# A change to a kernel

A Trainium2 kernel in Tile. Each change is traced through the code before it is run; then its result is given, and at the end why.

## The inputs

From the reference program:

~~~python
D_MODEL = 1024
BATCH = 1
SEQ = 128
DEPTH = 2
DEC_BATCH = 1
DEC_SEQ = 256
PAST_LEN = 128
GRID_W = 64
D_FF = 2816
S5_WIDTH = 512
S5_GROUP = 16
S5_GROUPS = S5_WIDTH // S5_GROUP
S5_STATE = 64
CONV_WIDTH = 256
CONV_K = 31
SG_WIDTH = 256
SG_CHUNK = 128
SG_HEADS = 4
SG_HEAD_DIM = SG_WIDTH // SG_HEADS
N_BRANCH = 3
IN_COLS = S5_WIDTH + 2 * CONV_WIDTH + 2 * SG_WIDTH
N_MOD = 9
EPS = 1e-6
kernel_name = 'hybrid_s5_conv_sgmlp_diffusion_step'
_first_inputs = setup_inputs
_narrow_inputs = setup_inputs
~~~

The reference program's inputs, by name, type and shape:

~~~text
x_prompt: float32 [1, 128, 1024]
x_sample: float32 [1, 256, 1024]
state_ssm: float32 [1, 2, 2, 32, 64, 2]
c: float32 [1, 1024]
c_ctx: float32 [1024]
w_mod: float32 [2, 1024, 9216]
b_mod: float32 [2, 9216]
norm_g: float32 [2, 3, 1024]
ffn_w1: float32 [2, 2, 1024, 5632]
ffn_w2: float32 [2, 2, 2816, 1024]
w_in: float32 [2, 1024, 1536]
w_gate: float32 [2, 1024, 3072]
b_gate: float32 [2, 3072]
s5_a_re: float32 [2, 2, 32, 64]
s5_a_im: float32 [2, 2, 32, 64]
s5_log_dt: float32 [2, 2, 32]
s5_b_re: float32 [2, 2, 32, 64, 16]
s5_b_im: float32 [2, 2, 32, 64, 16]
s5_c_re: float32 [2, 2, 32, 16, 64]
s5_c_im: float32 [2, 2, 32, 16, 64]
s5_d: float32 [2, 512]
s5_w_glu: float32 [2, 512, 512]
w_br_a: float32 [2, 512, 1024]
conv_w: float32 [2, 31, 256]
conv_b: float32 [2, 256]
conv_ln_g: float32 [2, 256]
conv_ln_b: float32 [2, 256]
w_br_b: float32 [2, 256, 1024]
sg_ln_g: float32 [2, 256]
sg_ln_b: float32 [2, 256]
sg_w: float32 [2, 4, 128, 128]
sg_b: float32 [2, 4, 128]
w_br_c: float32 [2, 256, 1024]
w_out: float32 [2, 1024, 1024]
final_g: float32 [1024]
~~~

## The kernel

This version passes the check below. Parts that the changes do not touch are left out, as marked.

~~~python
import math
from collections import deque
from functools import partial
from contextlib import ExitStack, nullcontext
import concourse.bass as bass
import concourse.tile as tile
from concourse import mybir
from concourse._compat import with_exitstack
from concourse.masks import make_identity
F32 = mybir.dt.float32
F32R = mybir.dt.float32r
I32 = mybir.dt.int32
AF = mybir.ActivationFunctionType
ALU = mybir.AluOpType
PSUM = bass.MemoryType.PSUM
DRAM = bass.MemoryType.DRAM
P = 128
DEPTH = 2
D = 1024
KD = D // P
NCTX = 128
NLAT = 256
NT = NCTX + NLAT
NX = NT + 2
SEGS = ((0, 0, NCTX), (1, NCTX, NT))
GRID_W = 64
DFF = 2816
FT = DFF // P
CHUNKS = ((0, 8), (8, 16), (16, 22))
NMOD = 9
EPS = 1e-6
G = 32
H = 16
PS = 64
TC = 8
CC = NCTX // TC
CL = NLAT // TC
NCH = CC + CL
EC = CC + 1
EL = CL + 1
NE = EC + EL
CONV_K = 31
PADW = CONV_K // 2
CW = NT + 3 * PADW
CO = CW - 2 * PADW
WU = 1024
MG = 2048
TWO_PI = 2.0 * math.pi
GELU_A = 0.044715
GELU_S = 2.0 * math.sqrt(2.0 / math.pi)
@with_exitstack
def hybrid_step(ctx: ExitStack, tc: tile.TileContext, I, pos_r, pos_c, y_prompt, y_sample, new_state):
# ... lines 53 to 55 left out
    cst = ctx.enter_context(tc.tile_pool(name="cst", bufs=1))
    wrp = ctx.enter_context(tc.tile_pool(name="wrp", bufs=3))
    whp = ctx.enter_context(tc.tile_pool(name="whp", bufs=3))
    hp = ctx.enter_context(tc.tile_pool(name="hp", bufs=1))
    ap_ = ctx.enter_context(tc.tile_pool(name="ap", bufs=8))
    tp = ctx.enter_context(tc.tile_pool(name="tp", bufs=2))
    mx = ctx.enter_context(tc.tile_pool(name="mx", bufs=1))
    sp = ctx.enter_context(tc.tile_pool(name="sp", bufs=1))
    ps_mm = ctx.enter_context(tc.tile_pool(name="ps_mm", bufs=4, space=PSUM))
    ps_ax = ctx.enter_context(tc.tile_pool(name="ps_ax", bufs=2, space=PSUM))
    ps_tb = ctx.enter_context(tc.tile_pool(name="ps_tb", bufs=2, space=PSUM))
    drm = ctx.enter_context(tc.tile_pool(name="drm", bufs=1, space=DRAM))
    def mm_bank():
        return ps_mm.tile([P, 512], F32, tag="mm", name="mm")
    def ax_bank():
        return ps_ax.tile([P, 512], F32, tag="ax", name="ax")
    def tb_bank():
        return ps_tb.tile([P, 512], F32, tag="tb", name="tb")
    def tmp(name, n=NT):
        if n <= 16:
            return tp.tile([P, n], F32, tag="tiny", name=name, bufs=8)
        return tp.tile([P, n], F32, tag="t", name=name, bufs=11)
    def c4(shape, name):
        return sp.tile(shape, F32, tag="c4", name=name, bufs=5)
    def c3(shape, name):
        return sp.tile(shape, F32, tag="c3", name=name, bufs=5)
    def c2(shape, name):
        return sp.tile(shape, F32, tag="c2", name=name, bufs=7)
    def m6(shape, name, dt=F32):
        return mx.tile(shape, dt, tag="m6", name=name, bufs=4)
    def s1(shape, name):
        return sp.tile(shape, F32, tag="s1", name=name, bufs=7)
    def tt(out, a, b, op, eng=None):
        (eng or dve).tensor_tensor(out, a, b, op=op)
    def mul(out, a, b, eng=None):
        tt(out, a, b, ALU.mult, eng)
    def add(out, a, b, eng=None):
        tt(out, a, b, ALU.add, eng)
    def sub(out, a, b, eng=None):
        tt(out, a, b, ALU.subtract, eng)
    def ts_(out, a, s1, s2=None, op0=ALU.mult, op1=None):
        if s2 is None:
            dve.tensor_scalar(out, a, s1, None, op0=op0)
        else:
            dve.tensor_scalar(out, a, s1, s2, op0=op0, op1=op1)
    def stt(out, a, s, b, op0=ALU.mult, op1=ALU.add):
        dve.scalar_tensor_tensor(out, a, s, b, op0=op0, op1=op1)
    def split(full, hi, lo):
        act.activation(hi, full, AF.Copy)
        sub(lo, full, hi.bitcast(F32))
    ident = cst.tile([P, P], F32, tag="ident", name="ident")
    make_identity(nc, ident)
    ones = cst.tile([P, P], F32, tag="ones", name="ones")
    pool.memset(ones, 1.0)
    eps_t = cst.tile([P, 1], F32, tag="eps", name="eps_t")
    pool.memset(eps_t, EPS)
    def transpose(out, in_, rows):
        pe.transpose(out, in_, ident[:rows, :rows])
    early = {"on": True}
    def ahead():
        return nullcontext() if early["on"] else tc.high_priority()
    def wraw(src, kt, ncol):
        raw = wrp.tile([P, WU], F32, tag="wr", name="wr")
        with ahead():
            nc.sync.dma_start(
                raw[:, : kt * ncol].rearrange("p (k c) -> p k c", c=ncol),
                src.rearrange("(k p) c -> p k c", p=P),
            )
        return raw
    def emit_unit(src):
        kt, ncol = src.shape[0] // P, src.shape[1]
        raw = wraw(src, kt, ncol)
        n = kt * ncol
        hi = whp.tile([P, WU], F32R, tag="wh", name="wh")
        lo = whp.tile([P, WU], F32R, tag="wl", name="wl")
        with ahead():
            split(raw[:, :n], hi[:, :n], lo[:, :n])
        return (
            hi[:, :n].rearrange("p (k c) -> p k c", c=ncol),
            lo[:, :n].rearrange("p (k c) -> p k c", c=ncol),
        )
    LOOK = 2
# ... lines 138 to 140 left out
    def prefetch(i):
        while len(ready) <= min(i, len(seq) - 1):
            ready.append(emit_unit(seq[len(ready)]))
    def next_unit(src):
        i = state["i"]
        state["i"] = i + 1
        assert str(seq[i]) == str(src), (i, seq[i], src)
        prefetch(i + LOOK)
        u = ready[i]
        ready[i] = None
        return u
    def proj_srcs(srcs):
        n = srcs[0].shape[0] // P
        return [s[k0 * P : k1 * P, :] for k0, k1 in kparts(n) for s in srcs]
    def mm3(out, w, x, k, cols, first, last):
        wh, wl = w
        xh, xl = x
        pe.matmul(out, wh[:, k, cols], xh, start=first, stop=False)
        pe.matmul(out, wh[:, k, cols], xl, start=False, stop=False)
        pe.matmul(out, wl[:, k, cols], xh, start=False, stop=last)
        for _ in range(3):
            if small:
                small.popleft()()
    small = deque()
    def flush():
        while small:
            small.popleft()()
    def mcols(m):
        return slice(m * P, (m + 1) * P)
    tracks = []
    def track(gen, rate, start=0):
        tracks.append([gen, rate, -start * rate])
    def tick():
        flush()
        for t in list(tracks):
            t[2] += t[1]
            while t[2] >= 1.0:
                t[2] -= 1.0
                try:
                    next(t[0])
                except StopIteration:
                    tracks.remove(t)
                    break
    def drain():
        for t in tracks:
            for _ in t[0]:
                pass
        tracks.clear()
    def kparts(n):
        return [(k, min(k + 4, n)) for k in range(0, n, 4)]
    def proj(srcs, xs, nt=NT, kfirst=False):
        n = srcs[0].shape[0] // P
        out = [(mm_bank(), mm_bank()) for _ in srcs]
        for k0, k1 in kparts(n):
            for s, o in zip(srcs, out):
                u = next_unit(s[k0 * P : k1 * P, :])
                if kfirst:
                    order = [(k, m) for k in range(k0, k1) for m in range(2)]
                else:
                    order = [(k, m) for m in range(2) for k in range(k0, k1)]
                for k, m in order:
                    mm3(o[m][:, :nt], u, xs[k], k - k0, mcols(m), k == 0, k == n - 1)
                tick()
        return out if len(srcs) > 1 else out[0]
    x = [cst.tile([P, NT], F32, tag=f"x{k}", name=f"x{k}") for k in range(KD)]
    tok = {}
    def load_tokens():
        posr = tmp("posr", 4 * (NLAT // GRID_W)).rearrange("p (k r) -> p k r", k=4)
        posc = tmp("posc", 4 * GRID_W).rearrange("p (k c) -> p k c", k=4)
        raws = []
        for t in range(3):
            raw = c4([P, D], "xraw")
            src = I["x_prompt"][0] if t == 0 else I["x_sample"][0, (t - 1) * P : t * P, :]
            nc.sync.dma_start(raw, src)
            raws.append(raw)
        nc.scalar.dma_start(posr, pos_r)
        nc.scalar.dma_start(posc, pos_c)
        tok["x"] = raws, posr, posc
    def tokens(k):
        raws, posr, posc = tok["x"]
        b = mm_bank()
        for t in range(3):
            transpose(b[:, t * P : (t + 1) * P], raws[t][:, k * P : (k + 1) * P], P)
        act.activation(x[k][:, :NCTX], b[:, :NCTX], AF.Copy)
        xv = x[k][:, NCTX:].rearrange("p (r c) -> p r c", c=GRID_W)
        bv = b[:, NCTX:NT].rearrange("p (r c) -> p r c", c=GRID_W)
        nr = NLAT // GRID_W
        if k < 4:
            pv = posr[:, k, :].unsqueeze(2).to_broadcast([P, nr, GRID_W])
        else:
            pv = posc[:, k - 4, :].unsqueeze(1).to_broadcast([P, nr, GRID_W])
        add(xv, bv, pv)
    pv_t = []
    bm_t = []
    def vector_rows(l, q):
        rows = tmp("rows", P)
        rows2 = tmp("rowsb", P)[:76, :]
        q.dma_start(rows2[0:72, :], I["b_mod"][l].rearrange("(k p) -> k p", p=P))
        q.dma_start(rows2[72:74, :], I["sg_ln_g"][l].rearrange("(k p) -> k p", p=P))
        q.dma_start(rows2[74:76, :], I["sg_ln_b"][l].rearrange("(k p) -> k p", p=P))
        r0 = 0
        for nm, pat in (
            ("norm_g", "i (k p) -> (i k) p"),
            ("b_gate", "(k p) -> k p"),
            ("s5_d", "(k p) -> k p"),
            ("conv_b", "(k p) -> k p"),
            ("conv_ln_g", "(k p) -> k p"),
            ("conv_ln_b", "(k p) -> k p"),
            ("conv_w", "t (k p) -> (t k) p"),
            ("final_g", "(k p) -> k p"),
        ):
            src = (I[nm] if nm == "final_g" else I[nm][l]).rearrange(pat, p=P)
            q.dma_start(rows[r0 : r0 + src.shape[0], :], src)
            r0 += src.shape[0]
        return rows, rows2
    def load_vectors(l, rows, rows2):
        b = ax_bank()
        transpose(b[:, :P], rows, P)
        pv = cst.tile([P, P], F32, tag=f"pv{l}", name=f"pv{l}")
        act.activation(pv, b[:, :P], AF.Copy)
        pv_t.append(pv)
        b = ax_bank()
        transpose(b[:, :76], rows2, 76)
        bm = cst.tile([P, 76], F32, tag=f"bm{l}", name=f"bm{l}")
        act.activation(bm, b[:, :76], AF.Copy)
        bm_t.append(bm)
    def svec(l, i):
        return bm_t[l][:, 72 + i : 73 + i]
    silu_c = cst.tile([P, KD, 32], F32, tag="silu_c", name="silu_c")
    def cond_rows():
        pool.memset(silu_c, 0.0)
        crow = tmp("crow", P)[:16, :]
        nc.scalar.dma_start(crow[0:8, :], I["c_ctx"].rearrange("(k p) -> k p", p=P))
        nc.scalar.dma_start(crow[8:16, :], I["c"][0].rearrange("(k p) -> k p", p=P))
        return crow
    def load_cond(crow):
        b = ax_bank()
        transpose(b[:, :16], crow, 16)
        for s in range(2):
            act.activation(silu_c[:, :, s], b[:, 8 * s : 8 * s + 8], AF.Silu)
    mod_t = [cst.tile([P, 72, 2], F32, tag=f"mod{l}", name=f"mod{l}") for l in range(DEPTH)]
    sc_t = [[cst.tile([P, KD, 2], F32, tag=f"sc{l}{i}", name=f"sc{l}{i}") for i in range(3)] for l in range(DEPTH)]
    gt_t = [[cst.tile([P, KD, 2], F32, tag=f"gt{l}{i}", name=f"gt{l}{i}") for i in range(3)] for l in range(DEPTH)]
    def mod_group(l, q):
        half = isinstance(q, tuple)
        if half:
            c0 = q[1] * 512
            starts = [c0, c0 + 256, D + c0, D + c0 + 256]
            parts = [I["w_mod"][l][:, :MG].rearrange("r (a b c) -> r a b c", a=2, b=2)[:, :, q[1], :]]
        else:
            n = min(MG, NMOD * D - q * MG)
            starts = [q * MG + i * n // 4 for i in range(4)]
            parts = [I["w_mod"][l][:, q * MG + c : q * MG + c + WU] for c in range(0, n, WU)]
        w = WU * len(parts) // 4
        nb = w // P
        def load(k):
            raws = []
            for src in parts:
                raw = c4([P, WU], "modw") if half and k > 3 else m6([P, WU], "modw")
                dst = raw.rearrange("p (a c) -> p a c", a=2) if half else raw
                with ahead():
                    nc.sync.dma_start(dst, src[k * P : (k + 1) * P])
                raws.append(raw)
            return raws
        if half:
            loaded = [load(k) for k in range(KD)]
            yield
        b = ax_bank()
        for k in range(KD):
            raws = loaded[k] if half else load(k)
            for s in range(4):
                i, c = divmod(s * w, WU)
                pe.matmul(
                    b[32 * s : 32 * s + 32, :w],
                    silu_c[:, k, :],
                    raws[i][:, c : c + w],
                    start=(k == 0),
                    stop=(k == KD - 1),
                    skip_group_check=True,
                )
            yield
        ev = sp.tile([P, 512], F32, tag="c2", name="modev", bufs=7)
        act.activation(ev[:, :w], b[:, :w], AF.Copy)
        yield
        b2 = ax_bank()
        for j in range(nb):
            transpose(b2[:, j * P : (j + 1) * P], ev[:, j * P : (j + 1) * P], P)
        src = b2[:, :w].rearrange("p (b s r) -> p b s r", s=4, r=32)
        for s, c0 in enumerate(starts):
            j0 = c0 // P
            bias = bm_t[l][:, j0 : j0 + nb].unsqueeze(2).to_broadcast([P, nb, 2])
            add(mod_t[l][:, j0 : j0 + nb, :], src[:, :, s, 0:2], bias)
    pick = cst.tile([P, 2, 32], F32, tag="pick", name="pick")
    pool.memset(pick, 0.0)
    for s_ in range(2):
        pool.memset(pick[:, s_, s_ : s_ + 1], 1.0)
    def mod_wide(l, c0, n=WU):
        acc = [c4([P, WU], f"macc{s}") for s in range(2)]
        for k in range(KD):
            raw = m6([P, WU], "modw")
            with ahead():
                nc.sync.dma_start(raw, I["w_mod"][l][k * P : (k + 1) * P, c0 : c0 + WU])
            for s in range(2):
                if k == 0:
                    act.activation(acc[s], raw, AF.Copy, scale=silu_c[:, k, s : s + 1])
                else:
                    stt(acc[s], raw, silu_c[:, k, s : s + 1], acc[s])
                yield
        w = WU // 4
        b = ax_bank()
        for s in range(4):
            for i in range(2):
                pe.matmul(
                    b[32 * s : 32 * s + 32, :w],
                    pick[:, i, :],
                    acc[i][:, s * w : (s + 1) * w],
                    start=(i == 0),
                    stop=(i == 1),
                    skip_group_check=True,
                )
        yield
        mod_out(l, b, [c0 + s * w for s in range(4)], w)
        yield
    def mod_out(l, b, starts, w):
        nb = w // P
        ev = sp.tile([P, 512], F32, tag="c2", name="modev", bufs=7)
        act.activation(ev[:, :w], b[:, :w], AF.Copy)
        b2 = ax_bank()
        for j in range(nb):
            transpose(b2[:, j * P : (j + 1) * P], ev[:, j * P : (j + 1) * P], P)
        src = b2[:, :w].rearrange("p (b s r) -> p b s r", s=4, r=32)
        for s, c0 in enumerate(starts):
            j0 = c0 // P
            bias = bm_t[l][:, j0 : j0 + nb].unsqueeze(2).to_broadcast([P, nb, 2])
            add(mod_t[l][:, j0 : j0 + nb, :], src[:, :, s, 0:2], bias)
    def mod_vec(l, i):
        return mod_t[l][:, 8 * i : 8 * i + 8, :]
    def norm_scale(l, i, k0=0, k1=KD):
        g = pv_t[l][:, 8 * i + k0 : 8 * i + k1].unsqueeze(2).to_broadcast([P, k1 - k0, 2])
        stt(sc_t[l][i][:, k0:k1, :], mod_vec(l, 3 * i + 1)[:, k0:k1, :], 1.0, g, op0=ALU.add, op1=ALU.mult)
    def gate_scale(l, i):
        ts_(gt_t[l][i], mod_vec(l, 3 * i + 2), 1.0 if i == 1 else 0.5)
    class Stats:
        def __init__(self):
            self.acc = None
            self.std = tmp("std", 4)
            self.loaded = False
        def on(self, m):
            sq = tmp("sq")
            act.activation(sq, x[m], AF.Square)
            if m == 0:
                self.acc = sq
            elif m < KD - 1:
                nacc = tmp("sqacc") if m == 1 else self.acc
                add(nacc, self.acc, sq)
                self.acc = nacc
            else:
                self.last = sq
            if m == 4 and not self.loaded:
                self.preload(sq)
        def preload(self, t):
            act.activation(self.std[:, 3:4], t[:, 0:1], AF.Sqrt, bias=eps_t)
            self.loaded = True
        def finish(self, b):
            cs = [slice(t * P, (t + 1) * P) for t in range(3)]
            for t in range(3):
                pe.matmul(b[:, t : t + 1], self.acc[:, cs[t]], ones[:, 0:1], start=True, stop=False)
                pe.matmul(b[:, t : t + 1], self.last[:, cs[t]], ones[:, 0:1], start=False, stop=True)
            act.activation(self.std[:, :3], b[:, :3], AF.Sqrt, bias=eps_t, scale=1.0 / D)
            self.rstd = tmp("rstd", 4)
            dve.reciprocal(self.rstd, self.std)
    def diag_rows(cols):
        dg = tmp("diag")
        for t in range(3):
            ts_(dg[:, t * P : (t + 1) * P], ident, cols[:, t : t + 1])
        return dg
    def bcast_diag(dg):
        b = ax_bank()
        pe.matmul(b[:, :NT], ones, dg, start=True, stop=True)
        return b
    class Lead:
        def __init__(self, l, i):
            self.sh = mod_vec(l, 3 * i)
            self.sc = sc_t[l][i]
            self.st = Stats()
            self.xs = []
            self.hs = []
        def raw(self):
            k = len(self.xs)
            hi = ap_.tile([P, NX], F32R, tag="ah", name="xh")
            lo = ap_.tile([P, NX], F32R, tag="al", name="xl")
            dve.tensor_copy(hi[:, NT:], self.sh[:, k, :])
            sub(lo[:, NT:], self.sh[:, k, :], hi[:, NT:].bitcast(F32))
            for s, a, e in SEGS:
                act.activation(hi[:, a:e], x[k][:, a:e], AF.Copy, scale=self.sc[:, k, s : s + 1])
                stt(
                    lo[:, a:e], x[k][:, a:e], self.sc[:, k, s : s + 1], hi[:, a:e].bitcast(F32),
                    op0=ALU.mult, op1=ALU.subtract,
                )
            self.xs.append((hi, lo))
        def steps(self):
            self.st.finish(ax_bank())
            dg = diag_rows(self.st.rstd)
            yield
            b = bcast_diag(dg)
            rb = tmp("rb")
            act.activation(rb, b[:, :NT], AF.Copy)
            self.rb = rb
            yield
            for k in range(KD):
                if k == 4:
                    yield
                t = tmp("nt")
                hi = hp.tile([P, NT], F32R, tag=f"hh{k}", name=f"hh{k}")
                lo = hp.tile([P, NT], F32R, tag=f"hl{k}", name=f"hl{k}")
                mul(t, x[k], rb)
                for s, a, e in SEGS:
                    sc, sh = self.sc[:, k, s : s + 1], self.sh[:, k, s : s + 1]
                    if k % 2:
                        ts_(t[:, a:e], t[:, a:e], sc, sh, op0=ALU.mult, op1=ALU.add)
                    else:
                        act.activation(t[:, a:e], t[:, a:e], AF.Identity, scale=sc, bias=sh)
                split(t, hi, lo)
                self.hs.append((hi, lo))
            yield
        def start(self):
            track(self.steps(), 1.0)
        def proj(self, src):
            return proj([src], self.xs, NX, True)
        def result(self, b):
            t = tmp("ld")
            s = tmp("lds", 2)
            with tc.high_priority():
                mul(t, b[:, :NT], self.rb)
                act.activation(s, b[:, NT:NX], AF.Copy)
            return t, s
    class First:
        def __init__(self):
            self.st = Stats()
            self.hs = []
        def root(self):
            self.st.finish(ax_bank())
            self.dg = diag_rows(self.st.rstd)
        def scale(self):
            b = bcast_diag(self.dg)
            self.xr = []
            for k in range(KD):
                t = ap_.tile([P, NX], F32, tag="al", name="xr")[:, :NT]
                mul(t, b[:, :NT], x[k])
                self.xr.append(t)
        def half(self, k0):
            sh, sc = mod_vec(0, 0), sc_t[0][0]
            def low(k):
                hi, lo = self.hs[k]
                sub(lo, self.xr[k], hi.bitcast(F32))
            for k in range(k0, k0 + 4):
                t = self.xr[k]
                hi = hp.tile([P, NT], F32R, tag=f"hh{k}", name=f"hh{k}")
                lo = hp.tile([P, NT], F32R, tag=f"hl{k}", name=f"hl{k}")
                for s, a, e in SEGS:
                    ts_(t[:, a:e], t[:, a:e], sc[:, k, s : s + 1], sh[:, k, s : s + 1], op0=ALU.mult, op1=ALU.add)
                act.activation(hi, t, AF.Copy)
                self.hs.append((hi, lo))
                if k > k0:
                    low(k - 1)
            low(k0 + 3)
    def residual(l, i, m, b):
        for s, a, e in SEGS:
            stt(x[m][:, a:e], b[:, a:e], gt_t[l][i][:, m, s : s + 1], x[m][:, a:e])
    def a_pair():
        hi = ap_.tile([P, NX], F32R, tag="ah", name="ah")
        lo = ap_.tile([P, NX], F32R, tag="al", name="al")
        return hi[:, :NT], lo[:, :NT]
    def ffn_srcs(l, j):
        w1 = I["ffn_w1"][l, j]
        w2 = I["ffn_w2"][l, j]
        for c0, c1 in CHUNKS:
            for f in range(c0, c1, 2):
                gu = [w1[:, f * P : (f + 2) * P], w1[:, DFF + f * P : DFF + (f + 2) * P]]
                if f == 0 and (l, j) == (0, 0):
                    yield from proj_srcs(gu)
                else:
                    for s in gu:
                        yield from proj_srcs([s])
            for n in range(4):
                yield from proj_srcs([w2[c0 * P : c1 * P, n * 2 * P : (n + 1) * 2 * P]])
    def ffn(l, j, i, ld, nxt, first=False):
        w1 = I["ffn_w1"][l, j]
        w2 = I["ffn_w2"][l, j]
        lead = 0 if first else 4
        if lead:
            ld.start()
        for ci, (c0, c1) in enumerate(CHUNKS):
            acts = []
            for f in range(c0, c1, 2):
                gu = [w1[:, f * P : (f + 2) * P], w1[:, DFF + f * P : DFF + (f + 2) * P]]
                sg = []
                av = []
                if f == 0 and first:
                    bg, bu = proj(gu, ld.hs, NT, True)
                else:
                    bg = ld.proj(gu[0]) if f < lead else proj([gu[0]], ld.hs)
                    bu = None
                for m in range(2):
                    if f < lead:
                        t, sh = ld.result(bg[m])
                        for s, a, e in SEGS:
                            act.activation(t[:, a:e], t[:, a:e], AF.Silu, bias=sh[:, s : s + 1])
                    else:
                        t = tmp("sg")
                        act.activation(t, bg[m][:, :NT], AF.Silu)
                    sg.append(t)
                if bu is None:
                    bu = ld.proj(gu[1]) if f == 0 else proj([gu[1]], ld.hs, kfirst=f == 2)
                for m in range(2):
                    if f < lead - 2:
                        t, sh = ld.result(bu[m])
                        for s, a, e in SEGS:
                            stt(t[:, a:e], t[:, a:e], sh[:, s : s + 1], sg[m][:, a:e], op0=ALU.add, op1=ALU.mult)
                    else:
                        t = tmp("av")
                        mul(t, bu[m][:, :NT], sg[m])
                    av.append(t)
                for m in range(2):
                    hl = a_pair()
                    split(av[m], *hl)
                    acts.append(hl)
            last = ci == len(CHUNKS) - 1
            final = isinstance(nxt, Final)
            for n in range(4):
                if final and last and n == 2:
                    track(nxt.steps(), 1.0)
                bs = proj([w2[c0 * P : c1 * P, n * 2 * P : (n + 1) * 2 * P]], acts)
                if last and n == 2 and not final:
                    drain()
                for m in range(2):
                    residual(l, i, 2 * n + m, bs[m])
                    if last:
                        nxt.st.on(2 * n + m)
                        if n >= 2 or final:
                            nxt.raw()
        if not final:
            while len(nxt.xs) < KD:
                nxt.raw()
    ms_d = [drm.tile([P, G, 2, P], F32, tag=f"ms{l}", name=f"ms{l}") for l in range(DEPTH)]
    my_d = [drm.tile([P, G, 2, P], F32, tag=f"my{l}", name=f"my{l}") for l in range(DEPTH)]
    k_d = [drm.tile([G, H, 15, H], F32, tag=f"kd{l}", name=f"kd{l}") for l in range(DEPTH)]
    mi_d = [drm.tile([P, G, P], F32, tag=f"mi{l}", name=f"mi{l}") for l in range(DEPTH)]
    rot_d = [drm.tile([P, 4, 2, G // 4, NE], F32, tag=f"rot{l}", name=f"rot{l}") for l in range(DEPTH)]
    rho_d = [drm.tile([P, 4, G // 4, NE], F32, tag=f"rhod{l}", name=f"rhod{l}") for l in range(DEPTH)]
    px_d = [drm.tile([P, 2, 2, TC, G], F32, tag=f"px{l}", name=f"px{l}") for l in range(DEPTH)]
    NG = DEPTH * G
    rho = cst.tile([P, NG], F32, tag="rho", name="rho")
    q_t = cst.tile([P, 2, NG], F32, tag="q_t", name="q_t")
    e8 = cst.tile([P, 2, NG], F32, tag="e8", name="e8")
    LO, HI = slice(0, PS), slice(PS, P)
    def cmul(o_r, o_i, a, b, shape, alloc):
        t1 = alloc(shape, "cm1")
        t2 = alloc(shape, "cm2")
        mul(t1, a[0], b[0])
        mul(t2, a[1], b[1])
        sub(o_r, t1, t2)
        t3 = alloc(shape, "cm1")
        t4 = alloc(shape, "cm2")
        mul(t3, a[0], b[1])
        mul(t4, a[1], b[0])
        add(o_i, t3, t4)
    LN2 = math.log(2.0)
    MAGIC = 12582912.0
# ... lines 610 to 625 left out
    def s5_params_in():
        q = nc.gpsimd
        raw = c2([NG, 3, 2, PS], "s5raw")
        ldt = tmp("s5ldt", 2)[:NG, :]
        for l in range(DEPTH):
            r = slice(l * G, (l + 1) * G)
            q.dma_start(raw[r, 0], I["s5_a_re"][l].rearrange("d g p -> g d p"))
            q.dma_start(raw[r, 1], I["s5_a_im"][l].rearrange("d g p -> g d p"))
            q.dma_start(ldt[r, :], I["s5_log_dt"][l].rearrange("d g -> g d"))
        return raw, ldt
    def s5_params():
        q = nc.gpsimd
        raw, ldt = s5_params_in()
        yield
        yield
        dt = tmp("s5dt", 2)[:NG, :]
        sc = tmp("s5sc", 8)[:NG, :]
        exp_(dt, ldt, sc.rearrange("p (i n) -> p i n", i=4))
        dve.tensor_copy(raw[:, 2], dt.unsqueeze(2).to_broadcast([NG, 2, PS]))
        b = tb_bank()
        for i in range(3):
            transpose(b[:, i * NG : (i + 1) * NG], raw[:, i].rearrange("r d p -> r (d p)"), NG)
        a3 = s1([P, 3, NG], "a3")
        act.activation(a3.rearrange("p i n -> p (i n)"), b[:, : 3 * NG], AF.Copy)
# ... lines 650 to 668 left out
        def horner(acc, cf):
            ts_(acc, y, cf[0], cf[1], op0=ALU.mult, op1=ALU.add)
            for c_ in cf[2:]:
                mul(acc, acc, y)
                ts_(acc, acc, c_, op0=ALU.add)
# ... lines 674 to 752 left out
    GB = 8
    GS = 4
# ... lines 755 to 762 left out
        def load_bc(gb):
            gs = slice(gb * GB, (gb + 1) * GB)
            braw = s1([P, 2, GB, H], "braw")
            for i, nm in enumerate(("s5_b_re", "s5_b_im")):
                for d in range(2):
                    q.dma_start(braw[d * PS : (d + 1) * PS, i], I[nm][l, d, gs].rearrange("g p h -> p g h"))
            cr = s1([P, 2, 2, PS], "cr")
            for i, nm in enumerate(("s5_c_re", "s5_c_im")):
                for d in range(2):
                    q.dma_start(cr[:, i, d, :], I[nm][l, d, gs].rearrange("g h p -> (g h) p"))
            return braw, cr
# ... lines 774 to 804 left out
                def pexp(tab, i):
                    v = tab[:, i, :, g0 + s0 : g0 + s0 + GS]
                    return v.rearrange("p n g -> p g n").unsqueeze(3).to_broadcast(sh)
                def vec(v):
                    return v[:, s0 : s0 + GS, :H].unsqueeze(2).to_broadcast(sh)
# ... lines 810 to 885 left out
    def gelu_sig(t, src):
        act.activation(t, src, AF.Square, scale=math.sqrt(GELU_A))
        stt(t, t, 1.0, src, op0=ALU.add, op1=ALU.mult)
        act.activation(t, t, AF.Sigmoid, scale=GELU_S)
    def cols(w, c0):
        return w[:, c0 : c0 + 2 * P]
    def jc(v):
        return v.rearrange("p (j c) -> p j c", j=TC)
    LAST = [
# ... lines 895 to 897 left out
    def mixer_srcs(l):
        w_in, w_gate = I["w_in"][l], I["w_gate"][l]
        for c0 in (0, 256, 1024, 1280, 768, 512):
            yield from proj_srcs([cols(w_in, c0)])
        for n in range(4):
            yield from proj_srcs([cols(w_gate, 2 * D + n * 2 * P)])
# ... lines 904 to 911 left out
    def mixer(l, ld, nxt):
# ... lines 913 to 916 left out
        gq = nc.gpsimd
        tq = nc.sync
        srow = s1([P, 2, PS, 2], "srow")[:G]
        gq.dma_start(srow, I["state_ssm"][0, l].rearrange("d g p r -> g d p r"))
        h0 = s1([P, 2, G], "h0")
        zd = drm.tile([G, H, TC, NCH], F32, tag=f"z_d{l}", name="z_d")
        yd = drm.tile([NT, G * H], F32, tag=f"y_d{l}", name="y_d")
# ... lines 924 to 939 left out
        U = m6([P, G, NCH], "U")
# ... lines 941 to 946 left out
        def fl(v):
            return v.rearrange("p g e -> p (g e)")
        def load_to(q):
            d = st5[q]
            d["rot"] = c3([P, 2, GB, NE], "m_rot")
            tq.dma_start(d["rot"], rot_d[l][:, q])
            d["rh"] = c2([P, GB, NE], "m_rho")
            tq.dma_start(d["rh"], rho_d[l][:, q])
            d["ms"] = []
            for s in range(2):
                t = c4([P, GS, 2, P], "m_ms")
                tq.dma_start(t, ms_d[l][:, q * GB + s * GS : q * GB + (s + 1) * GS])
                d["ms"].append(t)
        def state_in():
            b = tb_bank()
            for i in range(2):
                transpose(b[:, i * G : (i + 1) * G], srow[:, :, :, i].rearrange("g d p -> g (d p)"), G)
            act.activation(h0.rearrange("p r g -> p (r g)"), b[:, : 2 * G], AF.Copy)
        def to_state(q):
            d = st5[q]
            gs = slice(q * GB, (q + 1) * GB)
            XS = c3([P, 2, GB, NE], "m_xs")
# ... lines 969 to 971 left out
            def product(i, g, b):
                pe.matmul(
                    b[:, g * NCH : (g + 1) * NCH],
                    d["ms"][g // GS][:, g % GS, i, :],
                    U[:, q * GB + g, :],
                    start=True,
                    stop=True,
                )
            def take(i, b):
                bv = b[:, : GB * NCH].rearrange("p (g c) -> p g c", c=NCH)
                act.activation(XS[LO, i, :, 1:EC], bv[LO, :, :CC], AF.Copy)
                act.activation(XS[LO, i, :, EC + 1 :], bv[LO, :, CC:], AF.Copy)
                act.activation(XS[HI, i, :, 1:EC], bv[HI, :, CC - 1 :: -1], AF.Copy)
                act.activation(XS[HI, i, :, EC + 1 :], bv[HI, :, NCH - 1 : CC - 1 : -1], AF.Copy)
# ... lines 986 to 1024 left out
        def load_from(q):
            d = st5[q]
            d["my"] = []
            for s in range(2):
                t = c4([P, GS, 2, P], "m_my")
                tq.dma_start(t, my_d[l][:, q * GB + s * GS : q * GB + (s + 1) * GS])
                d["my"].append(t)
            d["mi"] = c4([P, GB, P], "m_mi")
            tq.dma_start(d["mi"], mi_d[l][:, q * GB : (q + 1) * GB])
# ... lines 1034 to 1051 left out
            def take():
                ysb = c2([P, TC, 4, H], "m_ysb")
                bv = b.rearrange("p (g i h) -> p i g h", g=4, h=H)
                yv = yd.rearrange("(c i) f -> c i f", i=TC)
                for half in range(2):
                    r = slice(64 * half, 64 * half + NCH)
                    act.activation(ysb[r], bv[r], AF.Copy)
                    f0 = q * P + 64 * half
                    bq.dma_start(yv[:, :, f0 : f0 + 64], ysb[r].rearrange("c i g h -> c i (g h)"))
                d["yt"] = c2([P, 3, P], "m_yt")
                gq.dma_start(d["yt"], yd[:, q * P : (q + 1) * P].rearrange("(t p) f -> p t f", p=P))
# ... lines 1063 to 1079 left out
        def ctx_states():
            b = tb_bank()
            for i in range(2):
                transpose(b[:G, i * P : (i + 1) * P], fin[:, i, :], P)
            frow = s1([P, 2, PS, 2], "frow")[:G]
            for i in range(2):
                act.activation(
                    frow[:, :, :, i], b[:G, i * P : (i + 1) * P].rearrange("g (d p) -> g d p", d=2), AF.Copy
                )
            gq.dma_start(new_state[0, l].rearrange("d g p r -> g d p r"), frow)
        sg = {}
        def sg_prep():
            sg["w"] = c2([P, 4, P], "sgw")
            gq.dma_start(sg["w"], I["sg_w"][l].rearrange("h q k -> q h k"))
            sg["b"] = s1([P, 2, P], "sgb")
            for h in range(4):
                gq.dma_start(
                    sg["b"][(h % 2) * 64 : (h % 2) * 64 + 64, h // 2, :], I["sg_b"][l, h].partition_broadcast(64)
                )
        def sg_weights():
            b = tb_bank()
            for h in range(4):
                transpose(b[:, h * P : (h + 1) * P], sg["w"][:, h, :], P)
            sg["wt"] = c2([P, 4, P], "sgt")
            act.activation(sg["wt"].rearrange("p h q -> p (h q)"), b, AF.Copy)
# ... lines 1105 to 1117 left out
        def sg_gelu():
            v = sg["v"]
            sg["g"] = c3([P, 3 * 2 * P], "vga")
            gelu_sig(sg["g"], v.rearrange("p t c -> p (t c)"))
# ... lines 1122 to 1141 left out
        def sg_u(part):
            if part == 0:
                for m in range(2):
                    g_ = tmp("ga")
                    gelu_sig(g_, us[m])
                    sg[m] = g_
            else:
                for m in range(2):
                    mul(us[m], us[m], sg[m])
# ... lines 1151 to 1184 left out
        def conv_taps(j0, j1):
            for j in range(j0, j1):
                for m, pad in enumerate(pads):
                    w = pv[:, 58 + 2 * j + m : 59 + 2 * j + m]
                    if j == 0:
                        acc = tmp("cacc", CO)
                        ts_(acc, pad[:, 0:CO], w, pv[:, 52 + m : 53 + m], op0=ALU.mult, op1=ALU.add)
                        cv.append(acc)
                    else:
                        stt(cv[m], pad[:, j : j + CO], w, cv[m])
        cst_ = {}
        def conv_mean():
            b = ax_bank()
            cst_["b"] = b
            for m in range(2):
                pe.matmul(b[:, :CO], ones, cv[m], start=(m == 0), stop=(m == 1))
        def conv_center():
            cst_["sq"] = []
            for m in range(2):
                stt(cv[m], cst_["b"][:, :CO], -1.0 / 256, cv[m])
                s = tmp("csq", CO)
                act.activation(s, cv[m], AF.Square)
                cst_["sq"].append(s)
        TOK = (0, NCTX + PADW, NCTX + PADW + P)
        def conv_var():
            b = ax_bank()
            for t in range(3):
                c = slice(TOK[t], TOK[t] + P)
                for m in range(2):
                    pe.matmul(b[:, t : t + 1], cst_["sq"][m][:, c], ones[:, 0:1], start=(m == 0), stop=(m == 1))
            sd = tmp("csd", 3)
            act.activation(sd, b[:, :3], AF.Sqrt, bias=eps_t, scale=1.0 / 256)
            rs = tmp("crs", 3)
            dve.reciprocal(rs, sd)
            cst_["dg"] = diag_rows(rs)
        def conv_bcast():
            cst_["rb"] = bcast_diag(cst_["dg"])
        def conv_scale():
            cst_["cn"] = []
            for m in range(2):
                cn = tmp("cn")
                for a, c0, n in ((0, 0, NCTX), (NCTX, NCTX + PADW, NLAT)):
                    mul(cn[:, a : a + n], cst_["rb"][:, a : a + n], cv[m][:, c0 : c0 + n])
                act.activation(cn, cn, AF.Identity, scale=pv[:, 54 + m : 55 + m], bias=pv[:, 56 + m : 57 + m])
                s = tmp("cs")
                act.activation(s, cn, AF.Sigmoid)
                cst_["cn"].append((cn, s))
        def conv_out():
            ybt = m6([P, 4, NT], "yb", F32R)
            for m, (cn, s) in enumerate(cst_["cn"]):
                mul(cn, cn, s)
                hl = ybt[:, 2 * m], ybt[:, 2 * m + 1]
                split(cn, *hl)
                ybs.append(hl)
# ... lines 1239 to 1285 left out
        state_in()
        track(side(), 1.0)
        bu = ld.proj(cols(w_in, 1024))
        for m in range(2):
# ... lines 1290 to 1300 left out
                    o = b3[t][:, : 2 * P]
                    pe.matmul(o, hh_[:, c], wh[:, k - k0, :], start=(k == 0), stop=False)
                    pe.matmul(o, hl_[:, c], wh[:, k - k0, :], start=False, stop=False)
                    pe.matmul(o, hh_[:, c], wl[:, k - k0, :], start=False, stop=(k == KD - 1))
            tick()
        v = c3([P, 3, 2 * P], "v")
        sg["v"] = v
        for t in range(3):
            act.activation(v[:, t, :], b3[t][:, : 2 * P], AF.Copy)
        bb2 = proj([cols(w_in, 768)], hs)
        sig = []
        for m in range(2):
            pad = tmp("pad", CW)
            pool.memset(pad, 0.0)
            pads.append(pad)
            s = tmp("csg")
            act.activation(s, bb2[m][:, :NT], AF.Sigmoid)
            sig.append(s)
        ba = proj([cols(w_in, 512)], hs)
        for m in range(2):
            pad = pads[m]
            c0 = 2 * PADW + NCTX
            mul(pad[:, PADW : PADW + NCTX], ba[m][:, :NCTX], sig[m][:, :NCTX])
            mul(pad[:, c0 : c0 + NLAT], ba[m][:, NCTX:NT], sig[m][:, NCTX:])
        def gate(br, n):
            bs = proj([cols(w_gate, br * D + n * 2 * P)], hs)
            out = []
            for m in range(2):
                i = br * KD + 2 * n + m
                out.append((bs[m][:, :NT], pv[:, 24 + i : 25 + i]))
            return out
        acc = [None] * KD
        for n in range(4):
            gts = []
            for src, bias in gate(2, n):
                gt = tmp("gt")
                act.activation(gt, src, AF.Sigmoid, bias=bias)
                gts.append(gt)
            bs = proj([cols(I["w_br_c"][l], n * 2 * P)], ycs)
            for m in range(2):
                i = 2 * n + m
                acc[i] = ap_.tile([P, NT], F32, tag="ah" if i < 4 else "al", name="acc")
                mul(acc[i], bs[m][:, :NT], gts[m])
        gbs = []
        for n in range(4):
            if n % 2 == 0:
                gbt = m6([P, 4, NT], "gate_b")
            for m, (src, bias) in enumerate(gate(1, n)):
                gt = gbt[:, 2 * (n % 2) + m]
                act.activation(gt, src, AF.Sigmoid, bias=bias)
                gbs.append(gt)
        terms = [2] * KD
        merged = [None] * KD
        def merge(m, bank, g):
            mul(g, bank, g)
            add(acc[m], acc[m], g)
            terms[m] -= 1
            if terms[m] == 0:
                hi = hp.tile([P, NT], F32R, tag=f"hh{m}", name=f"hh{m}")
                lo = hp.tile([P, NT], F32R, tag=f"hl{m}", name=f"hl{m}")
                split(acc[m], hi, lo)
                merged[m] = hi, lo
        gts = []
        yfs = []
        for op, n in LAST:
            if op == "gate":
                banks = gate(0, n)
                for bank, bias in banks:
                    gt = tmp("gt")
                    act.activation(gt, bank, AF.Sigmoid, bias=bias)
                    gts.append(gt)
            elif op == "glu":
                bs = proj([cols(I["s5_w_glu"][l], n * 2 * P)], yas)
                for m in range(2):
                    s = tmp("cs")
                    act.activation(s, bs[m][:, :NT], AF.Sigmoid)
                    y = ygs[2 * n + m]
                    mul(y, y, s)
                    hl = a_pair()
                    split(y, *hl)
                    yfs.append(hl)
            else:
                bs = proj([cols(I["w_br_" + op][l], n * 2 * P)], yfs if op == "a" else ybs)
                for m in range(2):
                    i = 2 * n + m
                    merge(i, bs[m][:, :NT], gts[i] if op == "a" else gbs[i])
        drain()
        for n in range(4):
            bs = proj([cols(I["w_out"][l], n * 2 * P)], merged)
            for m in range(2):
                residual(l, 1, 2 * n + m, bs[m])
                nxt.st.on(2 * n + m)
                nxt.raw()
    def mod_all(l, qs, after):
        for q in qs:
            yield from mod_group(l, q)
            after(l, q)
    def mod_wides(l, qs, after):
        for q in qs:
            for c0 in range(q * MG, min((q + 1) * MG, NMOD * D), WU):
                yield from mod_wide(l, c0)
            after(l, q)
    def after_mod(l, q):
        if isinstance(q, tuple):
            norm_scale(l, 0, 4 * q[1], 4 * q[1] + 4)
        elif q == 0:
            norm_scale(l, 0)
        elif q == 1:
            gate_scale(l, 0)
        elif q == 2:
            norm_scale(l, 1)
            gate_scale(l, 1)
        elif q == 3:
            norm_scale(l, 2)
        else:
            gate_scale(l, 2)
    def tables(l):
        if l == 0:
            yield from s5_params()
        yield from s5_rotations(l)
        yield from s5_tables(l)
    for l in range(DEPTH):
        seq += list(ffn_srcs(l, 0)) + list(mixer_srcs(l)) + list(ffn_srcs(l, 1))
    class Final:
        def __init__(self):
            self.st = Stats()
            self.xo = []
        def raw(self):
            k = len(self.xo)
            t = hp.tile([P, NT], F32, tag=f"hh{k}", name=f"xo{k}")
            ts_(t, x[k], pv_t[0][:, 120 + k : 121 + k])
            self.xo.append(t)
        def turn(self, ks, banks):
            for t, b in enumerate(banks):
                for k in ks:
                    transpose(b[:, (k % 4) * P : (k % 4 + 1) * P], self.xo[k][:, t * P : (t + 1) * P], P)
        def steps(self):
            yield
            self.lo = [ax_bank(), ax_bank(), tb_bank()]
            self.turn(range(4), self.lo)
            yield
            self.hi = [tb_bank(), mm_bank(), mm_bank()]
            yield
            self.turn((4, 5), self.hi)
            yield
        def out(self):
            self.st.finish(mm_bank())
            self.turn((6, 7), self.hi)
            for t in range(3):
                o = wrp.tile([P, D], F32, tag="wr", name=f"yo{t}")
                r = self.st.rstd[:, t : t + 1]
                ts_(o[:, :512], self.lo[t], r)
                act.activation(o[:, 512:], self.hi[t], AF.Copy, scale=r)
                dst = y_prompt[0] if t == 0 else y_sample[0, (t - 1) * P : t * P, :]
                (nc.sync if t != 1 else nc.scalar).dma_start(dst, o)
    crow = cond_rows()
    load_tokens()
    rows0 = vector_rows(0, nc.gpsimd)
    ld = First()
    mods = mod_all(0, [(0, 0)], after_mod)
    with tc.manual_schedule(engines={mybir.EngineType.Activation, mybir.EngineType.DVE}):
        load_cond(crow)
        ld.st.preload(ones)
        for k in range(KD):
            tokens(k)
            if k:
                ld.st.on(k - 1)
        ld.st.on(KD - 1)
        for k in range(4):
            next(mods)
        ld.root()
        load_vectors(0, *rows0)
        for k in range(2):
            next(mods)
        ld.scale()
        for _ in mods:
            pass
        prefetch(0)
        ld.half(0)
        prefetch(1)
    rest = mod_all(0, [(0, 1)], after_mod)
    next(rest)
    def second_half():
        yield from rest
        ld.half(4)
        early["on"] = False
        yield
    def other_vectors():
        rows1 = vector_rows(1, nc.gpsimd)
        yield
        load_vectors(1, *rows1)
        yield
    track(second_half(), 6.0)
    track(other_vectors(), 0.25, 8)
    for l in range(DEPTH):
        if l == 0:
            track(mod_all(0, [1], after_mod), 0.6)
            track(mod_all(0, [2, 3], after_mod), 0.4, 17)
            track(tables(0), 0.82, 4)
        else:
            track(mod_wides(1, [3, 4], after_mod), 1.0, 4)
        nxt = Lead(l, 1)
        ffn(l, 0, 0, ld, nxt, l == 0)
        ld, nxt = nxt, Lead(l, 2)
        mixer(l, ld, nxt)
        if l == 0:
            track(mod_all(0, [4], after_mod), 0.7)
            track(mod_all(1, [0, 1, 2], after_mod), 0.5, 14)
            track(tables(1), 0.75, 4)
        ld, nxt = nxt, Lead(l + 1, 0) if l + 1 < DEPTH else Final()
        ffn(l, 1, 2, ld, nxt)
        ld = nxt
    ld.out()
_INS = [
    "x_prompt", "x_sample", "state_ssm", "c", "c_ctx", "w_mod", "b_mod", "norm_g", "ffn_w1", "ffn_w2",
    "w_in", "w_gate", "b_gate", "s5_a_re", "s5_a_im", "s5_log_dt", "s5_b_re", "s5_b_im", "s5_c_re", "s5_c_im",
    "s5_d", "s5_w_glu", "w_br_a", "conv_w", "conv_b", "conv_ln_g", "conv_ln_b", "w_br_b",
    "sg_ln_g", "sg_ln_b", "sg_w", "sg_b", "w_br_c", "w_out", "final_g",
]
_OUTS = [
    ((1, NCTX, D), "float32"),
    ((1, NLAT, D), "float32"),
    ((1, DEPTH, 2, G, PS, 2), "float32"),
]
def _positions():
    import numpy as np
    quarter = D // 4
    omega = (1.0 / (np.float32(10000.0) ** (np.arange(quarter, dtype=np.float32) / np.float32(quarter)))).astype(
        np.float32
    )
    def emb(n):
        ang = np.arange(n, dtype=np.float32)[:, None] * omega[None, :]
        e = np.concatenate([np.sin(ang), np.cos(ang)], axis=-1).astype(np.float32)
        return np.ascontiguousarray(e.T.reshape(4, P, n).transpose(1, 0, 2))
    return emb(NLAT // GRID_W), emb(GRID_W)
def kernel(**inputs):
    import numpy as _np
    import concourse.bacc as _bacc
    import concourse.tile as _tile
    from concourse import mybir as _mybir
    from concourse.bass_utils import run_bass_kernel_spmd as _run
    nc = _bacc.Bacc("TRN2", target_bir_lowering=False, num_devices=1)
    arrays, ins, pos, args = {}, {}, [], []
    for name in _INS:
        a = _np.ascontiguousarray(inputs[name])
        arrays[f"in_{name}_dram"] = a
        ins[name] = nc.dram_tensor(
            f"in_{name}_dram", a.shape, _mybir.dt.from_np(a.dtype), kind="ExternalInput"
        ).ap()
    for name, a in zip(("pos_r", "pos_c"), _positions()):
        arrays[f"in_{name}_dram"] = a
        pos.append(nc.dram_tensor(f"in_{name}_dram", a.shape, F32, kind="ExternalInput").ap())
    for i, (shape, dtype) in enumerate(_OUTS):
        dt = _mybir.dt.from_np(_np.dtype(dtype))
        args.append(nc.dram_tensor(f"out_{i}_dram", shape, dt, kind="ExternalOutput").ap())
    with _tile.TileContext(nc) as tc:
        hybrid_step(tc, ins, *pos, *args)
    r = _run(nc, [arrays], core_ids=[0])
    return tuple(r.results[0][f"out_{i}_dram"] for i in range(len(_OUTS)))
~~~

## The check

Each version is built for the chip and then run in the instruction-level simulator with its race detector on. The run must end, and the outputs must be finite and agree with the reference within bounds. A version can fail by a data race, a semaphore race, a deadlock, NaN or inf, wrong values, a read of memory that it has not written, or a refusal by the build. The simulator fills memory that was never written with NaN and refuses most reads of bytes that still belong to an earlier tile. Tile gives a tile its slot at its first write; tiles of one tag take their slots in the order in which the code first writes them, while other ready work may be reordered; a deadlock over slots is found when the kernel is built.

## Change 1, to the kernel above

~~~diff
--- before.py
+++ after.py
@@ -338,8 +338,7 @@
         acc = [c4([P, WU], f"macc{s}") for s in range(2)]
         for k in range(KD):
             raw = m6([P, WU], "modw")
-            with ahead():
-                nc.sync.dma_start(raw, I["w_mod"][l][k * P : (k + 1) * P, c0 : c0 + WU])
+            nc.sync.dma_start(raw, I["w_mod"][l][k * P : (k + 1) * P, c0 : c0 + WU])
             for s in range(2):
                 if k == 0:
                     act.activation(acc[s], raw, AF.Copy, scale=silu_c[:, k, s : s + 1])
@@ -1498,15 +1497,16 @@
             track(mod_all(0, [2, 3], after_mod), 0.4, 17)
             track(tables(0), 0.82, 4)
         else:
-            track(mod_wides(1, [3, 4], after_mod), 1.0, 4)
+            track(tables(1), 0.78, 4)
+            track(mod_all(1, [3, 4], after_mod), 0.6, 14)
         nxt = Lead(l, 1)
         ffn(l, 0, 0, ld, nxt, l == 0)
         ld, nxt = nxt, Lead(l, 2)
         mixer(l, ld, nxt)
         if l == 0:
-            track(mod_all(0, [4], after_mod), 0.7)
-            track(mod_all(1, [0, 1, 2], after_mod), 0.5, 14)
-            track(tables(1), 0.75, 4)
+            track(mod_all(0, [4], after_mod), 1.0)
+            track(mod_all(1, [0], after_mod), 0.4, 14)
+            track(mod_wides(1, [1, 2], after_mod), 0.9, 14)
         ld, nxt = nxt, Lead(l + 1, 0) if l + 1 < DEPTH else Final()
         ffn(l, 1, 2, ld, nxt)
         ld = nxt
~~~

### Trace

1. Diff, in order.
 - `mod_wide`: the load of `raw` (tag `m6`, 4 slots) loses `with ahead()`. Shape, source and queue are unchanged.
 - `l == 1`, before `ffn(1, 0)`: `mod_wides(1, [3, 4])` goes. `tables(1)` enters at rate 0.78, start 4, and `mod_all(1, [3, 4])` at 0.6, start 14 (tags `m6`, `c2`, `ax`; the tables' own tags are partly unseen).
 - `l == 0`, before `ffn(0, 1)`: `mod_all(0, [4])` goes from 0.7 to 1.0. `mod_all(1, [0, 1, 2])` shrinks to `[0]` at 0.4. `mod_wides(1, [1, 2])` enters at 0.9, start 14 (`c4`, `m6`, `ax`, `c2`). `tables(1)` leaves.

2. Does the dropped `ahead()` remove an order? It yields `nullcontext()` or `tc.high_priority()`, and neither is a wait. The edge from the DMA into `raw` to `act.activation(acc[s], raw, ...)` comes from tile tracking. Only priority changes.

3. Are all 72 modulation columns of layer 1 still written, once each?
 - `mod_group(1, 0)`: n = 2048, starts 0, 512, 1024, 1536, w = 512.
 - `mod_wides` q=1: c0 = 2048, 3072; q=2: c0 = 4096, 5120. Each has w = 256 and starts c0 + 0, 256, 512, 768.
 - `mod_group(1, 3)`: 6144 to 8191. `mod_group(1, 4)`: n = min(2048, 1024) = 1024, 8192 to 9215.
 The union is 0 to 9215, with no gap or overlap. `bm_t[1]` is written by `other_vectors` in the first ffn.

4. Is each scale written before its reader in code order?
 An ffn ticks 16+8, 16+8 and 12+6 times, 66 in all, up to the `drain()` at the last chunk's n == 2.
 - `gate_scale(0, 2)`: about ten steps at rate 1.0, done by tick 10. The first `residual(0, 2, ...)` follows 16 ticks of gate/up work, so it sees written data.
 - `norm_scale(1, 0)`: `mod_all(1, [0])` needs about 10 steps and gets 52·0.4 ≈ 20. Its reader `nxt.raw()` starts only after `drain()`, because `n >= 2` guards it.
 - The wides: 4·18 = 72 steps, against 52·0.9 ≈ 46. Some 25 are left, and `drain()` runs them before `Lead(1, 0).raw()`. `gate_scale(1, 0)` and the q=2 scales are read in `ffn(1, 0)` or later.
 - q=3 and q=4: 20 steps against 52·0.6 ≈ 31. `norm_scale(1, 2)` is read in `mixer(1)`, `gate_scale(1, 2)` in `ffn(1, 1)`.
 No reader comes ahead of its writer.

5. Are the layer-1 tables ready for `mixer(1)`? It reads `ms_d[1]`, `rot_d[1]`, `my_d[1]` and so on. `tables(1)` is now tracked in `ffn(1, 0)`, and its `drain()` exhausts whatever remains before `mixer(l, ld, nxt)` is entered. `if l == 0: yield from s5_params()` ran in `ffn(0, 0)`; the printed carriers `rho`, `q_t` and `e8` are `cst` tiles of width NG = 64, covering both layers. The bodies of `s5_rotations` and `s5_tables` are partly left out. What they read beyond this cannot be seen, but they ran after `mixer(0)` in the earlier version too.

6. Can `m6` starve in `ffn(0, 1)`? A wide raw lives across one yield (s = 0, then s = 1). Meanwhile a `mod_group` step may take two raws and spend them at once in its matmuls. The peak held in code order is 1 + 2 = 3 of 4. First trip: W0, A0, A1, then `acc[1]` frees W0. A middle trip repeats this; in the drained tail only wides remain, one raw each. No request needs a tile released later in the code.

7. `c4` in the same ffn: two accumulators per wide, freed after the `pick` matmuls, 2 of 5. `tables(1)` is no longer there to compete. In `ffn(1, 0)` the wides are gone, so `tables(1)` meets only `mod_all`, which uses no `c4` for integer q.

8. PSUM `ax`, 2 slots. Tick 1 of `ffn(0, 1)`: `mod_group(0, 4)` opens b and holds it, then `Lead.steps` takes one for `finish`, freed by the Sqrt. Tick 2: `bcast_diag` takes that slot, freed by the copy to `rb`. The peak is 2.
 Later, group bank plus wide bank b make 2. In `mod_out` the copy to `ev` reads b last, before b2 is first written, so b2 has a slot. If the group asks for its own b2 while the wide's b is open, its first bank has already been emptied into `ev`. Again 2, so no cycle. Start flags cannot cross, as separate tiles sit in separate banks.

9. Operands: `stt` with a [P,1] scalar and the Copy with a `scale` pointer are SBUF operands, and the Trainium skill's ScalarE page allows a per-partition scale. The matmuls write 32-partition quadrants with `start=(i == 0)`. The PSUM page describes the zero region as bank × quadrants written, so the four groups stay independent.

10. Weighing: no fault stands. The riskiest new access is `mixer(1)` reading tables built only in `ffn(1, 0)`; `drain()` under `if last and n == 2 and not final` closes it. Next is the `ax` sharing at tick 1, closed by the early release in `finish`. What remains open is slot interplay inside the unprinted table code. The forecast is a pass.

Verdict before the run: it passes the check (chance of passing: 88 in 100).

### Result

The version passed the check.

## Why change 1 passed

A near version read memory that it had not written, or went out of bounds:

~~~text
RuntimeError: Attempt to read data for sbuf tensor gt02_120 (id: 28) accessed memory that's uninitialized
~~~

From that version to this one:

~~~diff
--- before.py
+++ after.py
@@ -1498,5 +1498,6 @@
             track(tables(0), 0.82, 4)
         else:
-            track(tables(1), 0.75, 6);track(mod_all(1, [3, 4], after_mod), 0.6, 0)
+            track(tables(1), 0.78, 4)
+            track(mod_all(1, [3, 4], after_mod), 0.6, 14)
         nxt = Lead(l, 1)
         ffn(l, 0, 0, ld, nxt, l == 0)
@@ -1504,6 +1505,7 @@
         mixer(l, ld, nxt)
         if l == 0:
-            track(mod_wides(0, [4], after_mod), 0.5)
-            track(mod_all(1, [0], after_mod), 0.6, 14);track(mod_wides(1, [1, 2], after_mod), 1.2, 4)
+            track(mod_all(0, [4], after_mod), 1.0)
+            track(mod_all(1, [0], after_mod), 0.4, 14)
+            track(mod_wides(1, [1, 2], after_mod), 0.9, 14)
         ld, nxt = nxt, Lead(l + 1, 0) if l + 1 < DEPTH else Final()
         ffn(l, 1, 2, ld, nxt)
~~~

The tightest place that the change touches is `gate_scale(0, 2)`, the only writer of `gt_t[0][2]`. Nothing drains it before `residual(0, 2, ...)` reads that tile in the first chunk of `ffn(0, 1)`; only the track's rate brings it in time. That chunk ticks 16 times for gate and up and twice for the first `w2` projection, so the first residual comes after tick 18.

`track(mod_all(0, [4], after_mod), 1.0)` needs ten `next` calls: eight k-steps, one after the copy to `ev`, and one that adds the bias and calls `after`. It finishes at tick 10; at the old rate 0.7 it finished at tick 15.

The near version had `track(mod_wides(0, [4], after_mod), 0.5)`. One `mod_wide` yields 18 times, so `after` comes on the 19th call, at tick 38. By tick 18 only nine calls had run, so the residual was written ahead of the tile's writer. The message names `gt02_120`; tag `gt{l}{i}` makes it `gt_t[0][2]`. It does not print the reading instruction, which is likely the first residual.

The deciding rule is Tile's: tile tracking orders a read only after writes already issued in code order. The message fits it.

On a chip. No chip run of this version is shown, and a pass in the simulator leaves that open.

The trace in hindsight. Step 4 decided it, with "done by tick 10" set against the first residual after the gate and up ticks (16, plus two for the first `w2` projection).

Step 4, "20 steps": false. Two integer groups yield 18 times and end on the 19th `next`; 31 calls still cover them.

Step 10 ranks the tables as the riskiest access, although `drain()` guards them; the gate scale has no drain before its reader and was the tighter deadline.

Step 5 rested partly on left-out table code. The pass settles, for the checker, that point and step 10's open doubt about slots in that code.

To carry over. When a generator that writes a tile is re-paced or swapped for one with more yields, count its `next` calls to the final write and compare that tick with the first reader's tick, unless a drain comes between them.
